# A change to a kernel

A Trainium2 kernel in raw Bass. Each change is traced through the code before it is run; then its result is given, and at the end why.

## The inputs

From the reference program:

~~~python
D_MODEL = 1024
BATCH = 1
SEQ = 512
DEPTH = 1
D_MIX = D_MODEL
D_REC = D_MIX // 2
D_ATT = D_MIX - D_REC
N_LRU_BLOCKS = 8
LRU_BLOCK = D_REC // N_LRU_BLOCKS
LRU_C = 8.0
CONV_WIDTH = 4
HEAD_DIM = 64
N_HEADS = D_ATT // HEAD_DIM
DILATED_PATTERNS = ((128, 1), (512, 4), (2048, 16))
ROPE_THETA = 10000.0
NORM_EPS = 1e-6
NEG_INF = -1e30
D_IN_PROJ = 2 * D_REC + 4 * D_ATT
SPLIT_IDX = (D_REC, 2 * D_REC, 2 * D_REC + D_ATT, 2 * D_REC + 2 * D_ATT, 2 * D_REC + 3 * D_ATT)
DEPTH_2 = 2
GRID_W = 64
CTX_LEN = 256
Q_BLOCK = 128
EPS = 1e-6
N_MOD = 6
A_HEADS = D_MODEL // 256
A_VDIM = 2 * HEAD_DIM
B_HEADS = D_MODEL // 128
B_KV_HEADS = B_HEADS // 4
B_GROUP = B_HEADS // B_KV_HEADS
A_Q = A_HEADS * 2 * HEAD_DIM
A_K = A_HEADS * 2 * HEAD_DIM
A_V = A_HEADS * A_VDIM
B_Q = B_HEADS * HEAD_DIM
B_K = B_KV_HEADS * HEAD_DIM
B_V = B_KV_HEADS * HEAD_DIM
EVEN_SPLITS = [A_Q, A_Q + A_K, A_Q + A_K + A_V, A_Q + A_K + A_V + B_Q, A_Q + A_K + A_V + B_Q + B_K]
MLA_NOPE = 64
def setup_inputs(seed=0):
    out = dict(first_inputs(seed))
    for name, value in second_inputs(seed + 1).items():
        if name != "x":
            out[name + "_2"] = value
    return out
def setup_inputs(seed=0):
    import zlib
    import numpy as np
    out = dict(_drawn_inputs(seed))
    spreads = {}
    factors = {'conv_b': 4.05,
     'b_rg_a': 8.0,
     'b_rg_x': 8.0,
     'b_ada_2': 4.578,
     'norm_mix_2': 3.808,
     'a_qk_norm_2': 6.244,
     'diff_lambda_2': 4.528,
     'a_subln_2': 2.972,
     'b_qk_norm_2': 8.0,
     'mla_q_norm_2': 8.0,
     'mla_kv_norm_2': 5.1,
     'mla_qk_norm_2': 8.0}
    for name, (base, spread) in spreads.items():
        noise = np.random.default_rng([zlib.crc32(name.encode()), seed]).standard_normal(out[name].shape)
        drawn = base * np.exp(spread * noise) if base else spread * noise
        out[name] = __import__('jax').numpy.asarray(drawn.astype(out[name].dtype))
    for name, factor in factors.items():
        out[name] = (out[name] * factor).astype(out[name].dtype)
    return out
~~~

## The kernel

This version passes the check below. Parts that the changes do not touch are left out, as marked.

~~~python
from contextlib import ExitStack
import numpy as np
import concourse.bass as bass
from concourse import mybir
ALU = mybir.AluOpType
ACT = mybir.ActivationFunctionType
F32 = mybir.dt.float32
FR = mybir.dt.float32r
I32 = mybir.dt.int32
U32 = mybir.dt.uint32
AX = mybir.AxisListType.X
D = 1024
# ... lines 13 to 33 left out
def perm(k):
    return slice(512 * (k // 4) + k % 4, 512 * (k // 4) + 512, 4)
def constants():
    ident = np.eye(128, dtype=np.float32)
    d = np.arange(128)[:, None] + 384 - np.arange(512)[None, :]
    c = ((d >= 0) & (d <= 128)).astype(int) + ((d >= 0) & (d % 4 == 0)) + ((d >= 0) & (d % 16 == 0))
    mask = np.where(c > 0, 0.0, -1e30) + np.log(np.maximum(c, 1))
# ... lines 41 to 51 left out
        row, col = (t // 64).astype(np.float32), (t % 64).astype(np.float32)
# ... lines 53 to 62 left out
        self.sems, self.n, self.found, self.bank = {}, {}, {}, {}
# ... lines 64 to 67 left out
    def up(self, name, *key, by=1):
        n = self.n[name] = self.n.get(name, 0) + by
        self.found[(name, *key)] = n
        return self.sem(name), by
# ... lines 72 to 80 left out
    def up(self, name, *key, by=1):
        return self.c.up(name, *key, by=by)
    def read(self, *label):
        return self.c.sem(f"read{self.c.bank[label][0]}"), 1
    def bank_of(self, label):
        return self.c.bank[label][0]
    def wait_ge(self, name, *key):
        if name == "read":
            b, v = self.c.bank[key]
            name = f"read{b}"
        elif name == "full":
            name = f"full{self.c.bank[key][0]}"
            v = self.c.value(name, key)
        else:
            v = self.c.value(name, key)
        if self.seen.get(name, 0) < v:
            self.e.wait_ge(self.c.sem(name), v)
            self.seen[name] = v
# ... lines 99 to 101 left out
    def fill(self, b, *label):
        n = self.n.get(b, 0)
        if n and self.e.seen.get(f"read{b}", 0) < n:
            self.e.e.wait_ge(self.c.sem(f"read{b}"), n)
            self.e.seen[f"read{b}"] = n
        self.n[b] = n + 1
        self.c.bank[label] = (b, n + 1)
        return b
    def full(self, *label):
        return self.e.up(f"full{self.c.bank[label][0]}", *label)
def program(nc, T, out, known):
    ctx = ExitStack()
    with ctx:
        C = Counts(nc, ctx, known)
        v, s, g, pe, sp = nc.vector, nc.scalar, nc.gpsimd, nc.tensor, nc.sync
        V, S, G, P, Q = (Engine("V", v, C), Engine("S", s, C), Engine("G", g, C), Engine("P", pe, C),
                         Engine("Q", sp, C))
        K = Banks(P, C)
        arena = nc.sbuf_tensor("AR", [128, 207 * 256], F32)
        AR = arena.__enter__()
        arena.__exit__(None, None, None)
        ctx.enter_context(nc.sbuf_tensor("gap0", [128, 15280], F32))
        RQ = ctx.enter_context(nc.sbuf_tensor("RQ", [128, 512], FR))
        ctx.enter_context(nc.sbuf_tensor("gap2", [128, 336], F32))
        RK = []
        for j in range(6):
            ctx.enter_context(nc.sbuf_tensor(f"gapk{j}", [128, 512], F32))
            RK.append(ctx.enter_context(nc.sbuf_tensor(f"RK{j}", [128, 512], FR)))
        PS = ctx.enter_context(nc.psum_tensor("PS", [128, 8, 512], F32))
        psf = PS[:].rearrange("p b n -> p (b n)")
        def bank(b):
            return PS[:, b, :]
# ... lines 134 to 147 left out
        M = Region(52, 11)
        XN0, H0, F0 = 63 * 256, 87 * 256, 111 * 256
# ... lines 150 to 153 left out
        HT6 = AR[:, H0:H0 + 24 * 256].rearrange("p (c t) -> p c t", c=8)
# ... lines 155 to 166 left out
        ident, sel, mask, inv = M.take(128), M.take(384), M.take(512), M.take(32)
        gq, gm = M.take(256), M.take(192)
# ... lines 169 to 177 left out
        MC = {j: M.take(16).rearrange("p (k m) -> p k m", m=2) for j in (0, 1, 3, 4)}
# ... lines 179 to 192 left out
        def col(name, i=0, n=None):
            a = ROW_AT[name] + i
            return COL[:, a:a + (n or 1)]
        LOADS, LOAD_AT, rr = [], {}, {}
        users = [[] for _ in range(12)]
        def add(key, src, shape, slot):
            LOAD_AT[key] = (slot, len(users[slot]), shape)
            users[slot].append(key)
            LOADS.append((key, src))
        def cyc(key, src, shape, slots):
            n = rr[tuple(slots)] = rr.get(tuple(slots), -1) + 1
# ... lines 204 to 210 stand in the diff
                for h in hs:
                    colchunk(("ada", l, j, h), w, j * 1024 + h * 512, j * 1024 + h * 512 + 512, slots)
        def expert_load(nm, l, e):
            for h in range(2):
# ... lines 215 to 230 stand in the diff
                expert_load("up", l, e)
# ... lines 232 to 243 left out
        for i in range(2):
            colchunk(("oute", i), T["w_out_even_2"][0], i * 512, i * 512 + 512, two)
# ... lines 246 to 261 stand in the diff
            slot, _, (k, n) = LOAD_AT[key]
            return SLOT[slot][:, 0:k * n].rearrange("p (c n) -> p c n", c=k)
        def weight_wait(e, key):
            e.wait_ge(f"w{LOAD_AT[key][0]}", key)
        def slot_freed(e, slot, key):
            kind = key[0]
            if kind == "ada":
                e.wait_ge("full", "ada", key[1], key[2], key[3])
# ... lines 270 to 285 left out
        RS, SSQ = {}, {}
        def rstd_mem(tag, n, tmp=None):
            tmp = st(3 * n) if tmp is None else tmp
            RS[tag] = (tmp[:, 0:n], tmp[:, n:2 * n], tmp[:, 2 * n:3 * n])
            return RS[tag][1]
        def dve_rstd_a(tag, ss, scale):
            v.tensor_scalar(RS[tag][0], ss, scale, EPS, ALU.mult, ALU.add).then_inc(*V.up("rs_a", tag))
        def act_rstd(tag):
            a, y, b = RS[tag]
            S.wait_ge("rs_a", tag)
            s.activation(y, a, ACT.Ln).then_inc(*S.up("rs_y", tag, 0))
            S.wait_ge("rs_y", tag, 0)
            s.activation(y, y, ACT.Exp, scale=-0.5).then_inc(*S.up("rs_y", tag))
        def dve_rstd_b(tag):
            a, y, b = RS[tag]
            V.wait_ge("rs_y", tag)
            v.tensor_tensor(b, y, y, ALU.mult).then_inc(*V.up("rs"))
            V.wait_ge("rs")
            v.tensor_tensor(b, b, a, ALU.mult).then_inc(*V.up("rs"))
            V.wait_ge("rs")
            v.tensor_scalar(b, b, -0.5, 1.5, ALU.mult, ALU.add).then_inc(*V.up("rs"))
            V.wait_ge("rs")
            v.tensor_tensor(y, y, b, ALU.mult).then_inc(*V.up("rs", tag))
# ... lines 309 to 321 left out
                e.wait_ge("full", "adab", l, j, ada_groups(l, j)[-1][0], 1)
# ... lines 323 to 351 left out
        def pe_ada_end(l, j, b, b2=None):
            P.wait_ge("d2", "x")
            P.wait_ge("read", "ada", l, j, 0)
            P.wait_ge("read", "ada", l, j, 1)
            if j in (2, 5):
                for n, (gi, si, np_) in enumerate(ada_groups(l, j)):
                    for h in range(2):
                        b_ = K.fill(b2 if b2 and h else b, "adab", l, j, gi, h)
                        pe.matmul(bank(b_)[0:np_, :], sel[:, 128 * si:128 * si + np_], row_mem(l, j)[:, 512 * h:512 * h + 512],
                                  start=True, stop=True).then_inc(*K.full("adab", l, j, gi, h))
            else:
                for hf, b_ in enumerate((b, b2)):
                    K.fill(b_, "adat", l, j, hf)
                    for k in range(4 * hf, 4 * hf + 4):
                        m = pe.transpose(bank(b_)[:, 128 * (k % 4):128 * (k % 4) + 128],
                                         row_mem(l, j)[:, perm(k) if j > 2 else slice(128 * k, 128 * k + 128)], ident)
                    m.then_inc(*K.full("adat", l, j, hf))
# ... lines 369 to 378 left out
                v.tensor_tensor(dst, RB0[:, 512 * h:512 * h + 512], src, ALU.add).then_inc(*V.read("ada", l, j, h))
            else:
                v.tensor_copy(dst, src).then_inc(*V.read("ada", l, j, h))
# ... lines 382 to 578 left out
        def pe_turn_p(A, i, behind=None):
# ... lines 580 to 592 left out
        def pe_attn(A, fill=None):
# ... lines 594 to 631 left out
        def act_attn(A, fill=None):
# ... lines 633 to 680 left out
        def dve_attn(A, fill=None):
# ... lines 682 to 723 left out
        def pool_pairs(A, fill=None):
# ... lines 725 to 753 left out
        def pe_pairs(A, fill=None):
# ... lines 755 to 785 left out
        def act_pairs(A, fill=None):
# ... lines 787 to 800 left out
        def dve_pairs(A, fill=None):
# ... lines 802 to 961 left out
            v.tensor_copy(COL[:, 24:NROWS], bank(7)[:, 0:NROWS - 24]).then_inc(*V.read("col"))
# ... lines 963 to 1152 left out
                    v.tensor_scalar(dst, dst, 0.5, 0.5, ALU.mult, ALU.add).then_inc(*V.up("gate", c, a))
# ... lines 1154 to 1472 left out
        HEADS = {0: (8, 0, 0), 1: (8, 1, 4), 3: (8, 2, 8), 4: (2, 3, 12)}
# ... lines 1474 to 1684 left out
        def moe_mem(l):
            R = dims(l)[1]
# ... lines 1687 to 1813 left out
        aC0 = [AR[:, H0 + 2560 + 256 * i:H0 + 2816 + 256 * i].rearrange("p (k c) -> p k c", c=128) for i in range(2)]
        acL = [AR[:, XN0 + 4096 + 512 * i:XN0 + 4608 + 512 * i] for i in range(2)]
# ... lines 1816 to 1846 stand in the diff
                        K.fill(b, kind + "0", e)
                        K.fill(b + 1, kind + "c", e)
                    if kind == "down":
                        P.wait_ge("read", "ta", 0, e)
# ... lines 1851 to 1855 left out
                    def latents():
                        for c in range(4):
                            op = aL0[e % 2][:, c, 64 * h:64 * h + 64] if kind == "down" else xF0[e % 2][:, 4 * h + c, 0:64]
                            for q_ in range(2):
                                t = pe.matmul(bank(b)[64 * q_:64 * q_ + 64, :], op, w[:, c, 512 * q_:512 * q_ + 512],
                                              start=(h == 0 and c == 0), stop=(h == 1 and c == 3),
                                              tile_position=(0, 64 * q_))
                        return t
                    def context():
                        for c in range(4):
                            if kind == "down":
                                o_ = 32 * (2 * h + c // 2)
# ... lines 1868 to 1874 left out
# ... lines 1875 to 1880 stand in the diff
                        m = latents()
                    m.then_inc(*P.up("used", (kind, 0, e, h)))
        def act_experts0():
            for kind, e, h in moe_order():
                if kind == "gate" and h == 1:
                    S.wait_ge("used", (kind, 0, e, 1))
                    if e >= 2:
                        S.wait_ge("full", "ta", 0, e - 2)
# ... lines 1889 to 2023 left out
                    v.tensor_tensor(xF1[e % 2], bank(V.bank_of(("tx", 1, e))).rearrange("p (k c) -> p k c", c=64),
                                    MG[4][:, :, 0:1].broadcast_to([128, 8, 64]), ALU.mult).then_inc(*V.read("tx", 1, e))
# ... lines 2026 to 2128 left out
        cqT = AR[:, F0:F0 + 1024].rearrange("p (c t) -> p c t", c=2)
        ckT = AR[:, F0 + 1024:F0 + 1792]
        krn = AR[:, F0 + 1792:F0 + 1984].rearrange("p (j f) -> p j f", j=6)
# ... lines 2132 to 2150 stand in the diff
            P.wait_ge("shp", 0)
            w = weight(("odd",))
            for k in range(8):
                c0 = 32 * (k % 4)
# ... lines 2155 to 2157 left out
        def pe_shift_rows():
            P.wait_ge("read", "sh")
            for m_, c0 in ((0, 0), (1, 256)):
                b = K.fill(7 - m_, "shb", m_)
                pe.matmul(bank(b)[:, c0:416], sel[:, 128 * m_:128 * m_ + 128], sh_row[:, c0:416], start=True, stop=True)\
                    .then_inc(*K.full("shb", m_))
# ... lines 2164 to 2166 left out
        def dve_shift_rows():
            for m_, c0 in ((0, 0), (1, 256)):
                V.wait_ge("full", "shb", m_)
                v.tensor_copy(SHB[m_], bank(7 - m_)[:, c0:416]).then_inc(*V.read("shb", m_))
# ... lines 2171 to 2176 stand in the diff
                S.wait_ge(f"xr{j}", 0)
                if j:
                    S.wait_ge("sqx", j - 1)
                s.activation(sq_x, XALL[:, j, :], ACT.Square, accum_out=ssx[:, j:j + 1]).then_inc(*S.up("sqx", j))
# ... lines 2181 to 2183 left out
        def pe_xT(j):
            P.wait_ge(f"xr{j}", 0)
            for hf in range(2):
                b = K.fill(4 + hf, "xT", j, hf)
                for k in range(4):
                    m = pe.transpose(bank(b)[:, 128 * k:128 * k + 128],
                                     XALL[:, j, 512 * hf + 128 * k:512 * hf + 128 * k + 128], ident)
                m.then_inc(*K.full("xT", j, hf))
        def dve_xT(j):
            m_ = 0 if j < 4 else 1
# ... lines 2194 to 2200 stand in the diff
        def dve_tables_odd():
            v.tensor_scalar(gm[:, 0:96], gm[:, 0:96], SC_MLA, None, ALU.mult).then_inc(*V.up("gm", 0))
            gv = gmt.rearrange("p (j c f) -> p j c f", j=4, c=2)
            V.wait_ge("gm", 0)
            V.wait_ge("grid", "o")
            V.wait_ge("full", "ada", 1, 1, 0)
            for i in range(2):
                gr_ = gm[:, 96 * i + 64:96 * i + 96]
                v.tensor_tensor(TM[:, i, :, 0, :], gv[:, :, 0, :], gr_.unsqueeze(1).broadcast_to([128, 4, 32]), ALU.mult)
                for q_ in range(4):
                    o_, p_ = 8 * q_, 8 * (q_ ^ 1)
                    v.tensor_tensor(TM[:, i, :, 1, o_:o_ + 8], gv[:, :, 1, o_:o_ + 8],
# ... lines 2213 to 2218 stand in the diff
            pe_ada_mm(1, 1, 0, 2)
# ... lines 2220 to 2224 left out
            pe_xT(0)
            pe_ada_mm(1, 2, 1, 1)
# ... lines 2227 to 2293 stand in the diff
            dve_xT(0)
# ... lines 2295 to 2297 left out
            dve_tables_odd()
# ... lines 2299 to 2368 stand in the diff
                n = 10 * gi + k - 3
                e.wait_ge("full", "ut", n // 10, n % 10)
        def grp_free(e, gi):
            if gi >= 2:
                e.wait_ge("full", "pv", "o", 16 * (gi - 2) + 15)
# ... lines 2374 to 2415 stand in the diff
                up_ = bank(S.bank_of(("up", gi, i)))
                if isq:
                    s.copy(A_[:, 0:384], up_[:, 0:384]).then_inc(*S.up("upA", gi, i))
                    s.activation(U_, up_[:, 0:384], ACT.Square).then_inc(*S.read("up", gi, i))
                else:
                    s.copy(A_, up_).then_inc(*S.up("upA", gi, i))
                    s.activation(U_[:, 0:256].rearrange("p (h f) -> p h f", h=4),
                                 up_.rearrange("p (h f) -> p h f", h=4)[:, :, 0:64], ACT.Square)\
# ... lines 2424 to 2430 stand in the diff
                S.wait_ge("upy")
                s.activation(q_[:, 8 + n_:8 + 2 * n_], q_[:, 8 + n_:8 + 2 * n_], ACT.Exp, scale=-0.5)\
                    .then_inc(*S.up("upy", gi, k))
# ... lines 2434 to 2440 stand in the diff
                V.wait_ge("read", "up", gi, k)
# ... lines 2442 to 2448 left out
                v.tensor_scalar(q_[:, 8:8 + n_], q_[:, 0:n_], 1.0 / 64, EPS, ALU.mult, ALU.add)\
# ... lines 2450 to 2456 stand in the diff
                Av = (A_[:, 0:384] if isq else A_).rearrange("p (h f) -> p h f", h=4)
# ... lines 2458 to 2470 left out
                if isq:
                    v.tensor_tensor(Av[:, :, 64:96], Av[:, :, 64:96],
                                    y_[:, 4:8].unsqueeze(2).broadcast_to([128, 4, 32]), ALU.mult)\
# ... lines 2474 to 2493 stand in the diff
                Wv = W_.rearrange("p (h f) -> p h f", h=4)
# ... lines 2495 to 2512 left out
        for gi in range(4):
# ... lines 2514 to 2529 left out
        def tensor():
# ... lines 2531 to 2553 left out
            pe_pairs(ATB, pe_fillB)
# ... lines 2555 to 2562 stand in the diff
            pe_moe(1)
        def vector():
# ... lines 2565 to 2597 left out
            V.wait_ge("gsc", 0)
# ... lines 2599 to 2606 stand in the diff
        def scalar():
# ... lines 2608 to 2637 left out
            act_moe(0)
# ... lines 2639 to 2646 stand in the diff
        def gpsimd():
# ... lines 2648 to 2654 left out
# ... lines 2655 to 2662 stand in the diff
# ... lines 2663 to 2665 left out
        def sync():
            for i, (key, src) in enumerate(LOADS):
# ... lines 2668 to 2672 left out
                if i == 3:
# ... lines 2674 to 2679 stand in the diff
# ... lines 2680 to 2686 left out
                if key[0:2] in (("gate", 0), ("up", 0)):
# ... lines 2688 to 2694 stand in the diff
                        Q.wait_ge("full", "xT", j, 1)
                    Q.wait_ge("sqx", 5)
                if key == ("ada", 1, 3, 1):
                    Q.wait_ge("full", "pv", "o", 47)
                    Q.wait_ge("upk", 3, 5)
                    Q.wait_ge("upU", 3, 9)
                if key == ("ada", 1, 4, 1):
                    Q.wait_ge("full", "pv", "o", 63)
                if slot == 11 and not no:
                    Q.wait_ge("full", "route", 1, 0)
                if slot == 9 and key[1] == 0:
# ... lines 2706 to 2730 left out
    arrays, T = {}, {}
# ... lines 2732 to 2734 left out
        T[name] = nc.dram_tensor(f"in_{name}_dram", a.shape, mybir.dt.from_np(a.dtype), kind="ExternalInput").ap()
# ... lines 2736 to 2743 left out
    T, out, arrays = declare(count, inputs)
    known = program(count, T, out, None)
    nc = _bacc.Bacc("TRN2", target_bir_lowering=False, num_devices=1)
    T, out, arrays = declare(nc, inputs)
# ... lines 2748 to 2750 left out
~~~

## The check

Each version is built for the chip and then run in the instruction-level simulator with its race detector on. The run must end, and the outputs must be finite and agree with the reference within bounds. A version can fail by a data race, a semaphore race, a deadlock, NaN or inf, wrong values, a read of memory that it has not written, or a refusal by the build. The simulator fills memory that was never written with NaN and refuses most reads of bytes that still belong to an earlier tile. The race detector takes semaphore waits and drains, with what follows from them, as order. Queue order serves between TensorE's matmuls and transposes, except in the row-tile case below; on another engine it does not order a compute instruction's write after an earlier compute instruction's read, whatever the distance. It also counts as data races, when nothing orders them, two engines on one PSUM bank and 32-partition quadrant, reads included; two matmuls from different row tiles of one tiling mode into one bank and quadrant; and two Pool instructions in which different Q7 cores both read or both write the same 16 partitions, the cores being counted from each operand's start partition. A wait on an engine's compute instruction covers its earlier compute instructions. Most reads of SBUF or PSUM bytes last written under another tensor's name are refused, padding included.

## Change 1, to the kernel above

~~~diff
--- before.py
+++ after.py
@@ -204,7 +204,7 @@
             add(key, src, shape, slots[n % len(slots)])
         def colchunk(key, w, n0, n1, slots):
             cyc(key, w[:, n0:n1].rearrange("(c p) n -> p c n", p=128), (w.shape[0] // 128, n1 - n0), slots)
-        two, eight, ten = [0, 1], [0, 1, 2, 3, 6, 9, 4, 5], [4, 5, 0, 1, 3, 11, 9, 6, 2, 10]
+        two, eight, ten = [0, 1], [0, 1, 2, 3, 6, 9, 4, 5], [4, 2, 0, 1, 3, 11, 9, 6, 5, 10]
         def ada_loads(l, js, slots, hs=(0, 1)):
             w = T["w_ada"][0] if l < 0 else T["w_ada_2"][l]
             for j in js:
@@ -215,16 +215,13 @@
                 if (nm, l, e, h) == ("up", 0, 0, 1):
                     ada_loads(0, [5], [4, 5])
                 if (nm, l, e, h) == ("gate", 1, 1, 0):
-                    ada_loads(1, [5], [6, 2])
+                    ada_loads(1, [5], [6, 5])
                 src = T[f"w_exp_{nm}_2"][l, e, h * 512:h * 512 + 512, :]
                 if (nm, l) == ("down", 0):
                     src = src.rearrange("(s p c) n -> p s (c n)", s=2, c=2)
                 else:
                     src = src.rearrange("(p c) n -> p (c n)", c=4)
-                if l == 0 and e == 15 and nm in ("up", "down"):
-                    add((nm, l, e, h), src, (4, 1024), ((4, 5) if nm == "up" else (6, 9))[h])
-                else:
-                    cyc((nm, l, e, h), src, (4, 1024), ten if l else eight)
+                cyc((nm, l, e, h), src, (4, 1024), ten if l else eight)
         def expert_loads(l):
             expert_load("gate", l, 0)
             for e in range(16):
@@ -246,16 +243,17 @@
         ada_loads(0, [3], [8, 7])
         ada_loads(0, [4], [4, 5])
         expert_loads(0)
-        ada_loads(1, [0, 1], [0, 1, 2, 3])
-        colchunk(("odd",), T["w_in_odd_2"][0], 0, 416, [5])
-        ada_loads(1, [2], [4], (0,))
-        ada_loads(1, [2], [0], (1,))
-        add(("kvup",), T["w_kv_up_2"][0], (1, 2048), 1)
-        add(("qup",), T["w_q_up_2"][0].rearrange("(c p) n -> p c n", p=128), (2, 1536), 0)
-        ada_loads(1, [3], [6, 2], (0,))
+        ada_loads(1, [0], [0, 1])
+        ada_loads(1, [1], [2], (0,))
+        colchunk(("odd",), T["w_in_odd_2"][0], 0, 416, [3])
+        ada_loads(1, [1], [6], (1,))
+        ada_loads(1, [2], [4, 5])
+        add(("kvup",), T["w_kv_up_2"][0], (1, 2048), 0)
+        add(("qup",), T["w_q_up_2"][0].rearrange("(c p) n -> p c n", p=128), (2, 1536), 1)
+        ada_loads(1, [3], [6, 5], (0,))
         for i in range(2):
             colchunk(("outo", i), T["w_out_odd_2"][0], i * 512, i * 512 + 512, two)
-        ada_loads(1, [3], [6, 2], (1,))
+        ada_loads(1, [3], [6, 5], (1,))
         ada_loads(1, [4], [3, 7])
         expert_loads(1)
         def weight(key):
@@ -1816,31 +1814,37 @@
         acC = [AR[:, XN0 + 5120 + 256 * i:XN0 + 5376 + 256 * i] for i in range(2)]
         def pe_experts0():
             xs, _ = moe_mem(0)
-            nb_ = 0
+            turns = [0]
+            def turn_x(e):
+                P.wait_ge(f"gath{e % 3}", 0, e)
+                for hf in range(2):
+                    turns[0] += 1
+                    b = K.fill(6 + turns[0] % 2, "tx", 0, e, hf)
+                    for k in range(4):
+                        m = pe.transpose(bank(b)[:, 96 * k:96 * k + 96], xs[e % 3][:, perm(4 * hf + k)],
+                                         ident[0:96, 0:96])
+                    m.then_inc(*K.full("tx", 0, e, hf))
+            def turn_a(e):
+                turns[0] += 1
+                b = K.fill(6 + turns[0] % 2, "ta", 0, e)
+                P.wait_ge("read", "up0", e)
+                for c in range(4):
+                    o_ = 256 * (c // 2) + c % 2
+                    m = pe.transpose(bank(b)[:, 128 * c:128 * c + 128], acL[e % 2][:, o_:o_ + 255:2], ident)
+                m.then_inc(*K.full("ta", 0, e))
+                turns[0] += 1
+                b = K.fill(6 + turns[0] % 2, "tc", 0, e)
+                P.wait_ge("read", "upc", e)
+                for c in range(2):
+                    m = pe.transpose(bank(b)[:, 128 * c:128 * c + 128], acC[e % 2][:, c::2], ident)
+                m.then_inc(*K.full("tc", 0, e))
             for kind, e, h in moe_order():
                 if kind == "turn_x":
-                    P.wait_ge(f"gath{e % 3}", 0, e)
-                    for hf in range(2):
-                        nb_ += 1
-                        b = K.fill(6 + nb_ % 2, "tx", 0, e, hf)
-                        for k in range(4):
-                            m = pe.transpose(bank(b)[:, 96 * k:96 * k + 96], xs[e % 3][:, perm(4 * hf + k)],
-                                             ident[0:96, 0:96])
-                        m.then_inc(*K.full("tx", 0, e, hf))
+                    if e < 2:
+                        turn_x(e)
                 elif kind == "turn_a":
-                    nb_ += 1
-                    b = K.fill(6 + nb_ % 2, "ta", 0, e)
-                    P.wait_ge("read", "up0", e)
-                    for c in range(4):
-                        o_ = 256 * (c // 2) + c % 2
-                        m = pe.transpose(bank(b)[:, 128 * c:128 * c + 128], acL[e % 2][:, o_:o_ + 255:2], ident)
-                    m.then_inc(*K.full("ta", 0, e))
-                    nb_ += 1
-                    b = K.fill(6 + nb_ % 2, "tc", 0, e)
-                    P.wait_ge("read", "upc", e)
-                    for c in range(2):
-                        m = pe.transpose(bank(b)[:, 128 * c:128 * c + 128], acC[e % 2][:, c::2], ident)
-                    m.then_inc(*K.full("tc", 0, e))
+                    if e == 15:
+                        turn_a(e)
                 else:
                     b = {"gate": 0, "up": 2, "down": 4}[kind]
                     if h == 0:
@@ -1875,6 +1879,10 @@
                         return t
                     if h == 0:
                         latents()
+                        if kind == "gate" and e:
+                            turn_a(e - 1)
+                        if kind == "down" and e + 2 < 16:
+                            turn_x(e + 2)
                         m = context()
                     else:
                         context()
@@ -2132,19 +2140,21 @@
         TM = AR[:, F0 + 1984:F0 + 2496].rearrange("p (s j c f) -> p s j c f", s=2, j=4, c=2)
         GRP = []
         for i in range(2):
-            o_ = F0 + 2496 + 6656 * i
+            o_ = F0 + 9152 - 6656 * i
             GRP.append((AR[0:96, o_:o_ + 2048].rearrange("p (h t) -> p h t", h=4),
                         AR[0:96, o_ + 2048:o_ + 5120].rearrange("p (h t) -> p h t", h=4),
                         AR[:, o_ + 5120:o_ + 6656].rearrange("p (j n) -> p j n", j=6)))
-        gmt = AR[:, XN0 + 5504:XN0 + 5760]
+        gmt = AR[:, XN0 + 5760:XN0 + 6016]
         raw = AR[:, XN0:XN0 + 2496].rearrange("p (j n) -> p j n", j=6)
         junk = AR[:, XN0 + 2496:XN0 + 2752]
         ss = st(18)
-        rstd_mem("odd0", 12)
-        rstd_mem("odd1", 6)
+        for j in range(6):
+            rstd_mem(("od", j), 3)
+        HTB = [AR[:, H0 + 1024 * i:H0 + 1024 * i + 1024].rearrange("p (k t) -> p k t", k=8) for i in range(3)]
+        sq_q, sq_k, sq_r = (AR[:, XN0 + o:XN0 + o + n] for o, n in ((2752, 256), (3008, 128), (3136, 32)))
         sh_row, sq_x = AR[:, XN0 + 4096:XN0 + 4512], AR[:, XN0 + 2752:XN0 + 3776]
         sh_pad = AR[:, XN0 + 4512:XN0 + 4768].rearrange("p (k m) -> p k m", m=32)
-        SHB = [AR[:, F0 + 15616:F0 + 16032], AR[:, F0 + 16032:F0 + 16192]]
+        SHB = [AR[:, F0 + 15808:F0 + 16224], AR[:, F0 + 16224:F0 + 16384]]
         def pe_shift():
             K.fill(7, "sh")
             weight_wait(P, ("odd",))
@@ -2171,6 +2181,8 @@
         def act_odd_x():
             S.wait_ge("scat", 0, 15)
             for j in range(6):
+                if j == 4:
+                    S.wait_ge("full", "ada", 1, 1, 1)
                 s.dma_start(XALL[:, j, :], T["x_rows"][128 * j:128 * j + 128, :]).then_inc(*S.up(f"xr{j}", 0, by=16))
             s.dma_start(gmt, T["k_gridm"]).then_inc(*S.up("grid", "o", by=16))
             for j in range(6):
@@ -2194,7 +2206,7 @@
             V.wait_ge("mod", 1, 1, m_)
             for hf in range(2):
                 V.wait_ge("full", "xT", j, hf)
-                v.tensor_tensor(HT6[:, 4 * hf:4 * hf + 4, 128 * j:128 * j + 128],
+                v.tensor_tensor(HTB[j % 3][:, 4 * hf:4 * hf + 4, :],
                                 bank(4 + hf).rearrange("p (k t) -> p k t", k=4),
                                 MG[1][:, 4 * hf:4 * hf + 4, m_:m_ + 1].broadcast_to([128, 4, 128]), ALU.mult)\
                     .then_inc(*V.read("xT", j, hf))
@@ -2213,6 +2225,11 @@
                                     gr_[:, p_:p_ + 8].unsqueeze(1).broadcast_to([128, 4, 8]), ALU.mult)\
                         .then_inc(*V.up("tm", i))
             v.memset(ss, 1.0).then_inc(*V.up("ss1", 0))
+        ODD = [("P", 0), ("T", 2), ("A", 0), ("B", 0), ("P", 1), ("T", 3), ("A", 1), ("B", 1), ("C", 0), ("G",),
+               ("P", 2), ("T", 4), ("A", 2), ("B", 2), ("C", 1), ("U", 0),
+               ("P", 3), ("T", 5), ("A", 3), ("B", 3), ("C", 2), ("U", 1), ("U", 2),
+               ("P", 4), ("A", 4), ("U", 3), ("B", 4), ("P", 5), ("A", 5), ("C", 3), ("U", 4), ("B", 5), ("U", 5),
+               ("C", 4), ("U", 6), ("U", 7), ("C", 5)] + [("U", i) for i in range(8, 15)]
         def pe_odd():
             pe_ada_mm(1, 0, 0, 7)
             pe_ada_mm(1, 0, 1, 6)
@@ -2227,67 +2244,53 @@
             pe_xT(1)
             pe_shift_rows()
             w = weight(("odd",))
-            for j in range(6):
-                b = K.fill((j + 2) % 4, "odd", j)
-                c0 = 0 if j < 4 else 256
-                for hf in range(2):
-                    P.wait_ge("read", "xT", j, hf)
-                for k in range(8):
-                    m = pe.matmul(bank(b)[:, c0:416], HT6[:, k, 128 * j:128 * j + 128], w[:, k, c0:416],
-                                  start=(k == 0), stop=(k == 7))
-                m.then_inc(*K.full("odd", j))
-                if j == 0:
-                    pe_ada_end(1, 2, 7)
-                if j < 4:
-                    pe_xT(j + 2)
-            P.wait_ge("lat", "k", 3)
-            for c in range(2):
-                b = K.fill(4 + c, "cq", c)
-                for j in range(4):
-                    m = pe.transpose(bank(b)[:, 128 * j:128 * j + 128], raw[:, j, 128 * c:128 * c + 128], ident)
-                m.then_inc(*K.full("cq", c))
-            for i, (j0, nj) in enumerate(((0, 4), (4, 2))):
-                b = K.fill(6 + i, "ck", i)
-                P.wait_ge("lat", "k", j0 + nj - 1)
-                for j in range(nj):
-                    m = pe.transpose(bank(b)[:, 128 * j:128 * j + 128], raw[:, j0 + j, 256:384], ident)
-                m.then_inc(*K.full("ck", i))
+            for kind, *a in ODD:
+                if kind == "T":
+                    pe_xT(a[0])
+                elif kind == "P":
+                    j = a[0]
+                    b = K.fill(j % 2, "odd", j)
+                    c0 = 0 if j < 4 else 256
+                    for hf in range(2):
+                        P.wait_ge("read", "xT", j, hf)
+                    for k in range(8):
+                        m = pe.matmul(bank(b)[:, c0:416], HTB[j % 3][:, k, :], w[:, k, c0:416], start=(k == 0),
+                                      stop=(k == 7))
+                    m.then_inc(*K.full("odd", j))
+                elif kind == "C":
+                    j = a[0]
+                    b = K.fill(2, "cT", j)
+                    P.wait_ge("lat", j)
+                    for c in range(0 if j < 4 else 2, 3):
+                        m = pe.transpose(bank(b)[:, 128 * c:128 * c + 128], raw[:, j, 128 * c:128 * c + 128], ident)
+                    m.then_inc(*K.full("cT", j))
+                elif kind == "G":
+                    pe_ada_end(1, 2, 7, 6)
+                elif kind == "U":
+                    pe_up(0, a[0])
         def act_odd():
             S.wait_ge("ss1", 0)
-            for j in range(6):
-                S.wait_ge("read", "odd", j)
-                if j < 4:
-                    if j:
-                        S.wait_ge("osq")
-                    s.activation(junk, raw[:, j, 0:256], ACT.Square, scale=1.0 / 16, accum_out=ss[:, 3 * j:3 * j + 1])\
-                        .then_inc(*S.up("osq"))
-                S.wait_ge("osq")
-                s.activation(junk[:, 0:128], raw[:, j, 256:384], ACT.Square, scale=float(128 ** -0.5),
-                             accum_out=ss[:, 3 * j + 1:3 * j + 2]).then_inc(*S.up("osq"))
-                S.wait_ge("osq")
-                s.activation(junk[:, 0:32], raw[:, j, 384:416], ACT.Square, scale=float(32 ** -0.5),
-                             accum_out=ss[:, 3 * j + 2:3 * j + 3]).then_inc(*S.up("osq", j))
-                if j == 3:
-                    act_rstd("odd0")
-            act_rstd("odd1")
+            for kind, *a in ODD:
+                if kind == "P":
+                    j = a[0]
+                    S.wait_ge("read", "odd", j)
+                    S.wait_ge("osq", j - 1) if j else S.wait_ge("sqx", 5)
+                    if j < 4:
+                        s.activation(sq_q, raw[:, j, 0:256], ACT.Square, scale=1.0 / 16, accum_out=ss[:, 3 * j:3 * j + 1])\
+                            .then_inc(*S.up("osq"))
+                    s.activation(sq_k, raw[:, j, 256:384], ACT.Square, scale=float(128 ** -0.5),
+                                 accum_out=ss[:, 3 * j + 1:3 * j + 2]).then_inc(*S.up("osq"))
+                    s.activation(sq_r, raw[:, j, 384:416], ACT.Square, scale=float(32 ** -0.5),
+                                 accum_out=ss[:, 3 * j + 2:3 * j + 3]).then_inc(*S.up("osq", j))
+                elif kind == "A":
+                    act_rstd(("od", a[0]))
+                elif kind == "U":
+                    act_up(0, a[0])
         def dve_odd():
-            def taken(j):
-                c0 = 0 if j < 4 else 256
-                V.wait_ge("rs", f"x{j // 3}")
-                V.wait_ge("read", "shb", j // 4)
-                V.wait_ge("full", "odd", j)
-                v.scalar_tensor_tensor(raw[:, j, c0:416], bank((j + 2) % 4)[:, c0:416], RS[f"x{j // 3}"][1][:, j % 3:j % 3 + 1],
-                                       SHB[j // 4], ALU.mult, ALU.add).then_inc(*V.read("odd", j))
-            def latents(j):
-                rr3, i = RS["odd0" if j < 4 else "odd1"][1], 3 * (j % 4)
-                if j < 4:
-                    v.tensor_scalar(raw[:, j, 0:256], raw[:, j, 0:256], rr3[:, i:i + 1], None, ALU.mult)\
-                        .then_inc(*V.up("lat"))
-                v.tensor_scalar(raw[:, j, 256:384], raw[:, j, 256:384], rr3[:, i + 1:i + 2], None, ALU.mult)\
-                    .then_inc(*V.up("lat", "k", j))
             dve_ada(1, 0)
             V.wait_ge("mcol", 1, 0)
-            v.tensor_copy(sh_pad.rearrange("p k (a m) -> p k a m", m=2), MC[0].unsqueeze(2).broadcast_to([128, 8, 16, 2]))                .then_inc(*V.up("shp", 0))
+            v.tensor_copy(sh_pad.rearrange("p k (a m) -> p k a m", m=2), MC[0].unsqueeze(2).broadcast_to([128, 8, 16, 2]))\
+                .then_inc(*V.up("shp", 0))
             dve_ada(1, 1)
             dve_shift()
             dve_ada_row(1, 2, 0)
@@ -2299,70 +2302,88 @@
             V.wait_ge("sqx", 2)
             dve_rstd_a("x0", ssx[:, 0:3], 1.0 / D)
             dve_rstd_b("x0")
-            dve_ada_end(1, 2)
-            dve_xT(2)
-            taken(0)
             V.wait_ge("sqx", 5)
             dve_rstd_a("x1", ssx[:, 3:6], 1.0 / D)
             dve_rstd_b("x1")
-            dve_xT(3)
-            taken(1)
-            dve_xT(4)
-            taken(2)
-            dve_xT(5)
-            taken(3)
-            V.wait_ge("osq", 3)
-            dve_rstd_a("odd0", ss[:, 0:12], 1.0)
-            dve_rstd_b("odd0")
-            V.wait_ge("rs", "odd0")
-            for j in range(4):
-                latents(j)
-            taken(4)
-            taken(5)
-            V.wait_ge("osq", 5)
-            dve_rstd_a("odd1", ss[:, 12:18], 1.0)
-            dve_rstd_b("odd1")
-            V.wait_ge("rs", "odd1")
-            latents(4)
-            latents(5)
-            for c in range(2):
-                V.wait_ge("full", "cq", c)
-                v.tensor_scalar(cqT[:, c, :], bank(4 + c), col("mla_q_norm_2", c), None, ALU.mult)\
-                    .then_inc(*V.read("cq", c))
-            for i, (j0, nj) in enumerate(((0, 4), (4, 2))):
-                V.wait_ge("full", "ck", i)
-                v.tensor_scalar(ckT[:, 128 * j0:128 * (j0 + nj)], bank(6 + i)[:, 0:128 * nj], col("mla_kv_norm_2"), None,
-                                ALU.mult).then_inc(*V.read("ck", i))
-            for i, (j0, j1) in enumerate(((0, 4), (4, 6))):
-                kr_, r3 = raw[:, j0:j1, 384:416], RS[f"odd{i}"][1].rearrange("p (j a) -> p j a", a=3)[:, :, 2:3]
-                v.tensor_tensor(kr_, kr_, r3.broadcast_to([128, j1 - j0, 32]), ALU.mult).then_inc(*V.up("krl", i))
-            V.wait_ge("krl", 1)
-            V.wait_ge("tm", 1)
-            v.tensor_tensor(krn[:, 0:4, :], raw[:, 0:4, 384:416], TM[:, 1, :, 0, :], ALU.mult).then_inc(*V.up("krw"))
-            kv_ = raw[:, 0:4, 384:416].rearrange("p j (q f) -> p j q f", q=4)
-            tv_ = TM[:, 1, :, 1, :].rearrange("p j (q f) -> p j q f", q=4)
-            jv_ = junk[:, 0:128].rearrange("p (j q f) -> p j q f", j=4, q=4)
+            nq = col("mla_q_norm_2", 0, 3)
+            for kind, *a in ODD:
+                if kind == "T":
+                    dve_xT(a[0])
+                elif kind == "P":
+                    j = a[0]
+                    c0 = 0 if j < 4 else 256
+                    V.wait_ge("rs", f"x{j // 3}")
+                    V.wait_ge("read", "shb", j // 4)
+                    V.wait_ge("full", "odd", j)
+                    v.scalar_tensor_tensor(raw[:, j, c0:416], bank(j % 2)[:, c0:416], RS[f"x{j // 3}"][1][:, j % 3:j % 3 + 1],
+                                           SHB[j // 4], ALU.mult, ALU.add).then_inc(*V.read("odd", j))
+                elif kind == "A":
+                    j = a[0]
+                    V.wait_ge("osq", j)
+                    dve_rstd_a(("od", j), ss[:, 3 * j:3 * j + 3], 1.0)
+                elif kind == "B":
+                    j = a[0]
+                    dve_rstd_b(("od", j))
+                    V.wait_ge("rs", ("od", j))
+                    r3 = RS[("od", j)][1]
+                    if j < 4:
+                        v.tensor_scalar(raw[:, j, 0:256], raw[:, j, 0:256], r3[:, 0:1], None, ALU.mult).then_inc(*V.up("lat"))
+                    v.tensor_scalar(raw[:, j, 256:384], raw[:, j, 256:384], r3[:, 1:2], None, ALU.mult)\
+                        .then_inc(*V.up("lat", j))
+                elif kind == "C":
+                    j = a[0]
+                    V.wait_ge("full", "cT", j)
+                    if j < 4:
+                        v.tensor_tensor(AR[:, F0:F0 + 1536].rearrange("p (c t) -> p c t", c=3)[:, :, 128 * j:128 * j + 128],
+                                        bank(2)[:, 0:384].rearrange("p (c t) -> p c t", c=3),
+                                        nq.unsqueeze(2).broadcast_to([128, 3, 128]), ALU.mult).then_inc(*V.read("cT", j))
+                    else:
+                        v.tensor_scalar(ckT[:, 128 * j:128 * j + 128], bank(2)[:, 256:384], nq[:, 2:3], None, ALU.mult)\
+                            .then_inc(*V.read("cT", j))
+                elif kind == "G":
+                    dve_ada_end(1, 2)
+                elif kind == "U":
+                    dve_up(0, a[0])
+        kr_w = junk[:, 0:32]
+        def pool_kr(j):
+            kr_ = raw[:, j, 384:416]
+            G.wait_ge("rs", ("od", j))
+            g.tensor_tensor(kr_, kr_, RS[("od", j)][1][:, 2:3].broadcast_to([128, 32]), ALU.mult).then_inc(*G.up("krl", j))
+            G.wait_ge("krl", j)
+            if j >= 4:
+                g.tensor_tensor(krn[:, j, :], kr_, gm[:, 160:192], ALU.mult).then_inc(*G.up("kr", j))
+                return
+            G.wait_ge("tm", 1)
+            if j:
+                G.wait_ge("kr", j - 1)
+            g.tensor_tensor(krn[:, j, :], kr_, TM[:, 1, j, 0, :], ALU.mult).then_inc(*G.up("krw"))
             for q_ in range(4):
-                v.tensor_tensor(jv_[:, :, q_, :], kv_[:, :, q_ ^ 1, :], tv_[:, :, q_, :], ALU.mult).then_inc(*V.up("krw"))
-            V.wait_ge("krw")
-            v.tensor_tensor(krn[:, 0:4, :], krn[:, 0:4, :], junk[:, 0:128].rearrange("p (j f) -> p j f", j=4), ALU.add)\
-                .then_inc(*V.up("kr"))
-            v.tensor_tensor(krn[:, 4:6, :], raw[:, 4:6, 384:416], gm[:, 160:192].unsqueeze(1).broadcast_to([128, 2, 32]),
-                            ALU.mult).then_inc(*V.up("kr", 5))
+                p_ = q_ ^ 1
+                g.tensor_tensor(kr_w[:, 8 * q_:8 * q_ + 8], kr_[:, 8 * p_:8 * p_ + 8], TM[:, 1, j, 1, 8 * q_:8 * q_ + 8],
+                                ALU.mult).then_inc(*G.up("krw"))
+            G.wait_ge("krw")
+            g.tensor_tensor(krn[:, j, :], krn[:, j, :], kr_w, ALU.add).then_inc(*G.up("kr", j))
+        def pool_odd():
+            for kind, *a in ODD:
+                if kind == "B":
+                    pool_kr(a[0])
+                elif kind == "U":
+                    pool_up(0, a[0])
         STM = [(AR[:, o_:o_ + 512], AR[:, p_:p_ + 384], AR[:, p_ + 384:p_ + 512], AR[:, p_ + 512:p_ + 544])
-               for o_, p_ in ((XN0 + 4096, XN0 + 4608), (H0 + 4608, H0 + 5120), (F0 + 15808, XN0 + 5152))]
+               for o_, p_ in ((XN0 + 4096, XN0 + 4608), (H0 + 4608, H0 + 5120))]
+        STM.append((mask, AR[:, XN0 + 5152:XN0 + 5536], AR[:, XN0 + 5536:XN0 + 5664], AR[:, XN0 + 5664:XN0 + 5696]))
         STM += [(AR[:, o_:o_ + 512], AR[:, o_ + 512:o_ + 896], AR[:, o_ + 896:o_ + 1024], AR[:, o_ + 1024:o_ + 1056])
-                for o_ in (H0, H0 + 1056, H0 + 2112)]
-        UP = [(j, False) for j in range(6)] + [(j, True) for j in range(4)]
+                for o_ in (H0 + 3072, F0 + 2496)]
+        UP = [[(0, False), (0, True), (1, False), (1, True), (2, False), (2, True), (3, False), (3, True), (4, False),
+               (5, False)]]
+        UP += [[(j, False) for j in range(6)] + [(j, True) for j in range(4)]] * 3
         LAG, STEPS = [5, 3, 3, 3], [15, 13, 13, 13]
         def stm(gi, k):
-            return STM[k % 6 if gi == 0 else (10 * gi + k) % 3]
+            return STM[k % 5 if gi == 0 else (10 * gi + k) % 3]
         def up_free(e, gi, k):
-            if gi == 0 and k < 6:
-                e.wait_ge("full", "ck", 1)
-                e.wait_ge("read", "odd", 5)
-            elif gi == 0:
-                e.wait_ge("full", "ut", 0, k - 6)
+            if gi == 0:
+                if k >= 5:
+                    e.wait_ge("full", "ut", 0, k - 5)
             elif gi == 1 and k < 3:
                 e.wait_ge("full", "ut", 0, 9)
             else:
@@ -2374,42 +2395,41 @@
         def pe_up(gi, i):
             if 0 <= i - LAG[gi] < 10:
                 k = i - LAG[gi]
-                b = K.fill((6, 2)[k % 2] if gi == 0 else 6, "ut", gi, k)
+                b = K.fill(6, "ut", gi, k)
                 P.wait_ge("upU", gi, k)
-                if not UP[k][1]:
+                if not UP[gi][k][1]:
                     P.wait_ge("upk", gi, k)
                 U_ = stm(gi, k)[1]
                 for h in range(4):
                     m = pe.transpose(bank(b)[0:96, 128 * h:128 * h + 128], U_[:, 96 * h:96 * h + 96], ident)
                 m.then_inc(*K.full("ut", gi, k))
             if i < 10:
-                j, isq = UP[i]
+                j, isq = UP[gi][i]
                 b = K.fill((7, 3)[i % 2] if gi == 0 else 7, "up", gi, i)
                 if isq:
                     weight_wait(P, ("qup",))
                     w = weight(("qup",))
-                    for c in range(2):
-                        P.wait_ge("read", "cq", c)
+                    P.wait_ge("read", "cT", j)
                     for c in range(2):
                         m = pe.matmul(bank(b)[:, 0:384], cqT[:, c, 128 * j:128 * j + 128],
                                       w[:, c, 384 * gi:384 * gi + 384], start=(c == 0), stop=(c == 1))
                 else:
                     weight_wait(P, ("kvup",))
                     w = weight(("kvup",))
-                    P.wait_ge("read", "ck", j // 4)
+                    P.wait_ge("read", "cT", j)
                     m = pe.matmul(bank(b), ckT[:, 128 * j:128 * j + 128], w[:, 0, 512 * gi:512 * gi + 512], start=True,
                                   stop=True)
                 m.then_inc(*K.full("up", gi, i))
         def act_up(gi, i):
             if 0 <= i - LAG[gi] < 10:
                 k = i - LAG[gi]
-                j, isq = UP[k]
+                j, isq = UP[gi][k]
                 grp_free(S, gi)
                 S.wait_ge("full", "ut", gi, k)
                 s.copy(GRP[gi % 2][0 if isq else 1][:, :, 128 * j:128 * j + 128],
                        bank(S.bank_of(("ut", gi, k)))[0:96, :].rearrange("p (h t) -> p h t", h=4)).then_inc(*S.read("ut", gi, k))
             if i < 10:
-                j, isq = UP[i]
+                j, isq = UP[gi][i]
                 A_, U_, W_, q_ = stm(gi, i)
                 up_free(S, gi, i)
                 S.wait_ge("full", "up", gi, i)
@@ -2424,7 +2444,7 @@
                         .then_inc(*S.read("up", gi, i))
             if 0 <= i - 1 < 10:
                 k = i - 1
-                n_ = 8 if UP[k][1] else 4
+                n_ = 8 if UP[gi][k][1] else 4
                 q_ = stm(gi, k)[3]
                 S.wait_ge("upa", gi, k)
                 s.activation(q_[:, 8 + n_:8 + 2 * n_], q_[:, 8:8 + n_], ACT.Ln).then_inc(*S.up("upy"))
@@ -2434,7 +2454,7 @@
         def dve_up(gi, i):
             if 0 <= i - 1 < 10:
                 k = i - 1
-                isq = UP[k][1]
+                isq = UP[gi][k][1]
                 A_, U_, W_, q_ = stm(gi, k)
                 n_, hw_ = (8, 96) if isq else (4, 64)
                 Sv = U_[:, 0:4 * hw_].rearrange("p (h f) -> p h f", h=4)
@@ -2450,7 +2470,7 @@
                     .then_inc(*V.up("upa", gi, k))
             if 0 <= i - 2 < 10:
                 k = i - 2
-                j, isq = UP[k]
+                j, isq = UP[gi][k]
                 A_, U_, W_, q_ = stm(gi, k)
                 n_ = 8 if isq else 4
                 a_, y_, z_ = q_[:, 8:8 + n_], q_[:, 8 + n_:8 + 2 * n_], q_[:, 0:n_]
@@ -2474,20 +2494,20 @@
                         .then_inc(*V.up("upw", gi, k))
         def pool_up(gi, i):
             k = i - 1
-            if 0 <= k < 10 and not UP[k][1]:
-                j = UP[k][0]
+            if 0 <= k < 10 and not UP[gi][k][1]:
+                j = UP[gi][k][0]
                 A_, U_, W_, q_ = stm(gi, k)
                 grp_free(G, gi)
                 G.wait_ge("read", "up", gi, k)
                 g.tensor_copy(GRP[gi % 2][2][:, j, :].rearrange("p (h f) -> p h f", h=4),
                               A_.rearrange("p (h f) -> p h f", h=4)[:, :, 64:128]).then_inc(*G.up("upv", gi, j))
-                G.wait_ge("kr", 5)
+                G.wait_ge("kr", j)
                 G.wait_ge("upr", gi, k)
                 g.tensor_copy(U_.rearrange("p (h f) -> p h f", h=4)[:, :, 64:96],
                               krn[:, j, :].unsqueeze(1).broadcast_to([128, 4, 32])).then_inc(*G.up("upk", gi, k))
             k = i - 2
             if 0 <= k < 10:
-                j, isq = UP[k]
+                j, isq = UP[gi][k]
                 A_, U_, W_, q_ = stm(gi, k)
                 Av = (A_[:, 0:384] if isq else A_).rearrange("p (h f) -> p h f", h=4)
                 Uv = U_.rearrange("p (h f) -> p h f", h=4)
@@ -2555,8 +2575,6 @@
             pe_oute()
             pe_moe(0)
             pe_odd()
-            for i in range(STEPS[0]):
-                pe_up(0, i)
             pe_pairs(ATO, lambda it: pe_up(it[1], it[2]))
             P.wait_ge("read", "pv", "o", 63)
             pe_outproj("outo", None, OT4)
@@ -2599,8 +2617,6 @@
             dve_outproj("oute", OT, gsc, tmps, 0)
             dve_moe(0)
             dve_odd()
-            for i in range(STEPS[0]):
-                dve_up(0, i)
             dve_pairs(ATO, lambda it: dve_up(it[1], it[2]))
             dve_outproj("outo", OT4, None, tmps, 1)
             dve_moe(1)
@@ -2639,8 +2655,6 @@
             s.preload_act_table_set("natural_log_exp_and_others")
             act_odd_x()
             act_odd()
-            for i in range(STEPS[0]):
-                act_up(0, i)
             act_pairs(ATO, lambda it: act_up(it[1], it[2]))
             act_outproj("outo", OT4, None)
             act_moe(1)
@@ -2655,8 +2669,7 @@
             pool_outproj("oute", tmps)
             pool_wr(0)
             pool_experts(0)
-            for i in range(STEPS[0]):
-                pool_up(0, i)
+            pool_odd()
             pool_pairs(ATO, lambda it: pool_up(it[1], it[2]))
             G.wait_ge("read", "pv", "o", 63)
             g.memset(RB0, 0.0).then_inc(*G.up("rb0", 1))
@@ -2674,6 +2687,8 @@
                     sp_loads_rows()
                 if i == 6:
                     sp_loads_late()
+                if key == ("kvup",):
+                    Q.wait_ge("xr5", 0)
                 if key[0] == "ada" and key[3] == 1 and key[2] in (2, 5):
                     sp_bias(key[1], key[2])
                 if key == ("up", 0, 0, 1):
@@ -2688,7 +2703,7 @@
                     Q.wait_ge("full", "oute", 1, 5)
                 if key == ("wout", 0):
                     Q.wait_ge("full", "yasq")
-                if slot == 6 and key[1] == 0:
+                if slot == 6 and key[1] == 0 and key[0] != "ada":
                     Q.wait_ge("xw", 0)
                 if key == ("ada", 1, 3, 0):
                     for j in (4, 5):
~~~

### Trace

1. Hunks in order.
 - Slots: `ten` swaps 2 and 5. `("ada",1,5)` goes to `[6, 5]`. The last layer-0 experts return to `cyc`.
 - Loads: ada(1,0) goes to 0,1; ada(1,1) to 2 and 6; odd from 5 to 3; ada(1,2) to 4,5; kvup to 0, qup to 1; ada(1,3) to 6,5. `ada_loads(1, [4], [3, 7])` is unchanged.
 - `pe_experts0`: transposes move between `latents()` and `context()`, banks 6/7.
 - Memory: `GRP` halves swap; `gmt`, `SHB` and scratch move; `HTB` is new.
 - `act_odd_x`: a wait before row 4.
 - `dve_xT` writes `HTB`; the `ODD` schedule drives PE, ACT, DVE and Pool.
 - `STM` has five slots for group 0, one using `mask`; `UP` becomes per group.
 - Call sites: separate up loops vanish. Q: `xr5` wait before kvup; the slot 6 `xw` wait skips ada.

2. Expert cycle. 16 experts × 3 × 2 = 96 loads, a multiple of 8. If `eight` has no other user, the last loads, 92 to 95, take slots 6, 9, 4, 5. Each later ada load follows an expert in the same slot, so `slot_freed` covers it. `cyc` on (6,5) gives (1,3,0) slot 6, (1,3,1) slot 5, then (1,5) slots 6, 5.

3. Expert transposes. turn_x(0) and turn_x(1) run at their old places, turn_x(2) inside down 0, turn_x(15) inside down 13. turn_a(0) runs inside gate 1, turn_a(14) inside gate 15, turn_a(15) at its own item. Could gate h=1 wait on a later turn? ACT at gate e waits for `ta` of e-2, issued in gate e-1. Banks 6/7 are outside gate 0/1, up 2/3 and down 4/5, and `K.fill` waits for reads. turn_a sits between accumulating matmuls of other banks, whose bits it leaves alone. No fault appears.

4. XALL rows. Q holds ("ada",1,3,0), slot 6, for `xT` of j 4 and 5, so rows 4,5 share slot 6. ada(1,1,1) now sits there, and ACT waits `"full", "ada", 1, 1, 1` before row 4's DMA. That orders the write behind PE's read. Can the new `xr5` wait hang Q? The loads that lead to xr5 are queued ahead of kvup, as are odd and ada(1,2). No cycle shows.

5. HTB ring. T3 writes HTB[0]; DVE has passed P0's `"full", "odd", 0`. T4 follows P1, T5 follows P2. HTB ends at H0+3072, where STM[3] begins (to 4128); STM[1] is H0+4608 to 5664. Closed.

6. Banks in ODD: odd 0/1, cT 2, up 7/3, ut 6, xT 4/5, ada ends 7/6. All go through `K.fill`, and every reader posts `read`. PE and DVE walk the same list, so bank 2's C(1) waits for DVE's C(0) read, which comes earlier. U(i) at PE needs `upU` of i-5; ACT, DVE and Pool produce it in earlier U items. For U(5) the first `ut` is k=0, whose stages ran in U0 to U2. Nothing deadlocks.

7. Scratch. `sq_q` reuses `sq_x` after `sqx` 5, then `osq` j-1. `kr_w` waits `kr` j-1. Pool operands are all SBUF. `gmt` 5760..6016 avoids STM[2], 5152..5696. `mask` is overwritten; its other readers are left out. C(j) writes 512 columns per c with c stride 512: cqT 0..1024, then ckT 1024.., which matches the old views.

8. Where do the slots lie? `SLOT` is left out, but old constants locate some.
 - Odd weights need 8 × 416 = 3328 words. Old odd was in slot 5, and old SHB began at F0+15616 = F0+12288+3328. So slot 5 starts at F0+12288.
 - `dve_tables_odd` writes TM at F0+1984 and waits for ada(1,1,0), in slot 2 before and after. So slot 2 is F0..4096.
 - Old (1,3,1), in slot 2, waited for pv 47 (old GRP[0], F0+2496..9152), `upk` 3,5 (krn) and `upU` 3,9. This agrees.
 - The natural filling is slot 3 at F0+4096 and slot 4 at F0+8192. Old gate(1,0) in 4,5 came after pv 63, as GRP[1] at F0+9152 requires.

9. The new (1,3,1) in slot 5, F0+12288..16384, meets GRP[0], now F0+9152..15808, with groups 0 and 2. The retained wait for pv 47 suffices. Slot 2 is next loaded by gate(1,0,1), behind the pv 63 wait in Q. Also covered.

10. What of ("ada",1,4,0)? `cyc` on (3,7) puts it in slot 3, F0+4096..8192 by step 8. Before, that was inside GRP[0], free after pv 47, which (1,3,1) awaited just ahead in Q. Now GRP[1] is `o_ = F0 + 9152 - 6656` = F0+2496, to F0+9152, so slot 3 lies wholly inside it. GRP[1] serves group 3, read by pv 48 to 63. The only printed pv 63 wait on Q is `if key == ("ada", 1, 4, 1)`, one load later. Slot 3's prior user is odd, whose release concerns the projection, finished long before. So after pv 47 and `upU` 3,9, Q may issue the slot 3 DMA while PE still reads group 3's keys and queries from there.

11. Could another wait close it? The outo loads ahead wait for kvup and qup, finished before group 3's attention. Some Q lines are left out, but the old layout did not need a pv 63 wait there, and the diff adds none.

12. STM[4] at F0+2496..3552 overlaps GRP[1]; group 1 writes only after `"full", "ut", 0, 9` via `up_free`. Pool's early copy to GRP[0][2], F0+14272..15808, follows `up` 0,0, hence PE's ada(1,2,1) in slot 5, and misses SHB at 15808. Odd in slot 3, F0+4096..7424, is untouched until after P5. These close.

13. Weighing: the ODD pipeline looks consistent. The GRP swap moved group 3's live buffer under slot 3, while the guard on slot 3's load still matches the old order. The slot address is inferred, but several constants agree. The forecast is a data race: the DMA of ("ada",1,4,0) against the group 3 accesses of GRP[1]. Wrong values would come second.

Verdict before the run: it fails with a data race (chance of passing: 24 in 100).

### Result

The version failed with a data race.

~~~text
RaceCondition: Single-core race (core 0)
WRITE(AR) without proper synchronization with prior op READ(AR) which is PE instruction #5922, but this WRITE is only synchronized with PE instructions through #5912. The current op is SDMA packets on HWDGE queue of SP (qSPDynamicHW) engines 0,1,2,3,4,5,6,7,8,9,10,11,12,13,14,15 (#187 on engine 0).
Prior Instruction I-7455 :  PE Matmult wait:S[s_read0]>=132 out=[dt.float32@PS_set:[[4096, 128], [1, 512]]] in=[dt.float32@AR_set+32960:[[52992, 96], [1, 512]], dt.float32@AR_set+31168:[[52992, 96], [1, 128]]] start_tensor_calc=True stop_tensor_calc=True tile_size=(128, 128) tile_position=(0, 0) 
Current Instruction I-17194 :  SP DMACopy wait:S[s_full1]>=33 out=[dt.float32@AR_set+32512:[[52992, 128], [512, 8], [1, 512]]] in=[dt.float32@in_w_ada_2_dram_set+6295552:[[6144, 128], [786432, 8], [1, 512]]] queue=qSPDynamicHW mode=Copy oob_is_err=True cce_op=AluOpType.bypass single_packet=False ant_dge_precooked=True  update:S[s_w3]+=16
~~~

## Trying a fix

Step 10 found this fault. Source offset 6295552 = 1024*6144 + 4096 names ("ada", 1, 4, 0); destination 32512 is F0+4096, slot 3. The PE operands, 32960 and 31168, are GRP[1]'s keys at o_+2048 and queries at o_+256. The pv 63 wait must move one load earlier.

~~~diff
--- before.py
+++ after.py
@@ -2714,5 +2714,5 @@
                     Q.wait_ge("upk", 3, 5)
                     Q.wait_ge("upU", 3, 9)
-                if key == ("ada", 1, 4, 1):
+                if key == ("ada", 1, 4, 0):
                     Q.wait_ge("full", "pv", "o", 63)
                 if slot == 11 and not no:
~~~

Q now waits for pv 63 before the slot 3 load; that count follows PE's last reads of GRP[1], and ("ada", 1, 4, 1) stays covered because Q issues it later. A deadlock would need PE to use the ("ada", 1, 4, 0) weights before pv 63, which the printed pair fill, only pe_up, does not suggest. A later fault in the reordered layer-1 loads, hidden so far, is the larger risk. Chance of passing: 85 in 100.

The patched version passed the check.

The run confirms that the moved pv 63 wait removes the reported race, and that neither a deadlock nor a second fault shows; the patched version was not run on a chip. The patch cures the fault, and gives up only the overlap of the ("ada", 1, 4, 0) load with group 3's attention, and that overlap was the race itself. That PE does not need those weights earlier rested on left-out lines; the run bears it out for the simulator.

## Why change 1 failed

A load into a slot must wait for the last use, read or write, of the bytes under it. Before the change slot 3 lay in GRP[0], whose last user was group 2, so the pv 47 wait protected it. On a chip the load could overwrite keys still being read (not run): the Trainium skill's "Trainium Architecture — The Big Picture" says that engines run in parallel and synchronize only through semaphores.

The trace in hindsight. Step 10 decided it, and the run with its wait moved agrees. Two side statements are false, though neither touches the verdict. Step 2 says that each later ada load follows an expert in its slot, but (1,3,0) follows (1,1,1) in slot 6, (1,3,1) follows (1,2,1) in slot 5, and (1,4,0) follows odd in slot 3, as step 10 itself says. Step 7 says that C(j) writes 512 columns per c, but each C(j) with j below 4 writes 128, and only C(0) to C(3) together fill the 512. Step 8 inferred the slot addresses from old constants, as `SLOT` is left out; the first run's message settles slot 3 alone. Steps 2, 4 and 11 rested partly on left-out lines, such as most of `slot_freed`. The pass of the patched version settles the doubts of steps 3 to 7, 9 and 12 for the simulator.

To carry over. When a change moves buffers that share memory with load slots, recompute for each slot which buffer, and so which last use, now lies under it, and check that the wait for that use stands on the queue at or before the next load into that slot, not behind it.
